# A change to a kernel

A Trainium2 kernel in Tile. Each change is traced through the code before it is run; then its result is given, and at the end why.

## The inputs

From the reference program:

~~~python
D_MODEL = 1024
BATCH = 1
SEQ = 1024
DEPTH = 1
N_MIXERS = 2
N_A_LAYERS = (DEPTH + N_MIXERS - 1) // N_MIXERS
N_B_LAYERS = DEPTH // N_MIXERS
A_HEADS = D_MODEL // 128
A_HEAD_DIM = 128
A_V_DIM = 128
Q_RANK = 256
KV_RANK = 256
IDX_HEADS = 8
IDX_DIM = 64
TOPK_MAX = 256
Q_BLOCK = 128
A_IN = Q_RANK + KV_RANK + IDX_DIM + IDX_HEADS
NUM_BUCKETS = 32
MAX_DISTANCE = 128
G_HEADS = 4
G_KD = D_MODEL // 2
G_VD = D_MODEL
G_DK = G_KD // G_HEADS
G_DV = G_VD // G_HEADS
G_RANK = 16
GATE_TAU = 16.0
CHUNK = 64
B_IN = 2 * G_KD + 2 * G_VD + G_RANK
D_FF = 2816
CONV_WIDTH = 3
EPS = 1e-6
kernel_name = "hybrid_dsa_gla_convffn"
_drawn_inputs = setup_inputs
def setup_inputs(seed: int = 0) -> dict:
    key = jax.random.key(seed)
    ks = iter(jax.random.split(key, 40))
    f32 = jnp.float32
    def w(shape, fan_in):
        return jax.random.normal(next(ks), shape, f32) * fan_in ** -0.5
    def gain(shape):
        return 1.0 + 0.05 * jax.random.normal(next(ks), shape, f32)
    def small(shape, s=0.02):
        return s * jax.random.normal(next(ks), shape, f32)
    nA, nB = N_A_LAYERS, N_B_LAYERS
    return {
        "x": jax.random.normal(next(ks), (BATCH, SEQ, D_MODEL), f32),
        "c": jax.random.normal(next(ks), (BATCH, D_MODEL), f32),
        "rel_bias": small((NUM_BUCKETS, A_HEADS), 0.2),
        "a_w_in": w((nA, D_MODEL, A_IN), D_MODEL),
        "a_g_cq": gain((nA, Q_RANK)),
        "a_g_ckv": gain((nA, KV_RANK)),
        "a_w_uq": w((nA, Q_RANK, A_HEADS * A_HEAD_DIM), Q_RANK),
        "a_w_uk": w((nA, A_HEADS, A_HEAD_DIM, KV_RANK), A_HEAD_DIM),
        "a_w_uv": w((nA, A_HEADS, KV_RANK, A_V_DIM), KV_RANK),
        "a_w_qi": w((nA, Q_RANK, IDX_HEADS * IDX_DIM), Q_RANK),
        "a_w_o": w((nA, A_HEADS * A_V_DIM, D_MODEL), A_HEADS * A_V_DIM),
        "b_w_in": w((nB, D_MODEL, B_IN), D_MODEL),
        "b_w_g2": w((nB, G_RANK, G_KD), G_RANK),
        "b_b_g": small((nB, G_KD)),
        "b_g_norm": gain((nB, G_VD)),
        "b_w_o": w((nB, G_VD, D_MODEL), G_VD),
        "ada_w": w((DEPTH, D_MODEL, 6 * D_MODEL), D_MODEL),
        "ada_b": small((DEPTH, 6 * D_MODEL)),
        "g_mix": gain((DEPTH, D_MODEL)),
        "g_ffn": gain((DEPTH, D_MODEL)),
        "f_w_in": w((DEPTH, D_MODEL, 2 * D_FF), D_MODEL),
        "f_conv_w": w((DEPTH, CONV_WIDTH, D_FF), CONV_WIDTH),
        "f_conv_b": small((DEPTH, D_FF)),
        "f_w_out": w((DEPTH, D_FF, D_MODEL), D_FF),
        "g_final": gain((D_MODEL,)),
    }
def setup_inputs(seed=0):
    import zlib
    import numpy as np
    out = dict(_drawn_inputs(seed))
    spreads = {}
    factors = {'rel_bias': 4.442, 'a_g_cq': 4.461, 'a_g_ckv': 3.092, 'g_mix': 3.35, 'f_conv_b': 6.658}
    for name, (base, spread) in spreads.items():
        noise = np.random.default_rng([zlib.crc32(name.encode()), seed]).standard_normal(out[name].shape)
        drawn = base * np.exp(spread * noise) if base else spread * noise
        out[name] = __import__('jax').numpy.asarray(drawn.astype(out[name].dtype))
    for name, factor in factors.items():
        out[name] = (out[name] * factor).astype(out[name].dtype)
    return out
~~~

## The kernel

This version passes the check below. Parts that the changes do not touch are left out, as marked.

~~~python
import heapq
import math
from contextlib import ExitStack
import numpy as np
import concourse.bass as bass
import concourse.tile as tile
from concourse import mybir
F = mybir.dt.float32
R = mybir.dt.float32r
U = mybir.dt.uint32
BF = mybir.dt.bfloat16
AF = mybir.ActivationFunctionType
OP = mybir.AluOpType
T, D, P = 1024, 1024, 128
NT, KD = T // P, D // P
H, HD, RANK = 8, 128, 256
IH, ID = 8, 64
A_IN = 584
NSEL = 256
DFF = 2816
NF = DFF // P
EPS = 1e-6
MASKED = -1.0e30
NEAR = 2 * P
NSLOT = 35
PASSES = 5
FILL_A = 4
FILL_1 = (3, 8, 13, 18, 23, 28)
FILL_2 = (0, 2, 4, 6, 8, 10)
SPLIT = 6
LAGS = ((0, 0), (1, 2), (2, 3), (3, 4))
STEPS_D = (0, 2, 4, 6, 8, 10, 12, 14, 16, 18)
STEEP = 2.0 ** 26
TOPK_STEPS = 26
ADA_AT, ADA_STEP = 10, 0.9
ON_ACT = (5, 7)
WO_AT = (24, 32, 38, 41, 44, 46, 48, 49)
I32 = mybir.dt.int32
LATER = (1.5, 3.0, 1.5)
LEAD = 2
D_LAG = 3
APART = 5
END_DVE = {(1, 0), (1, 1), (3, 0), (3, 1), (5, 0), (5, 1), (7, 1)}
END_LATER = (0.6, 1.9, 0.9, 1.4)
LOAD_AT = (3, 3)
FO_AT = (2, 4, 7)
def body(ctx, tc, a):
    nc = tc.nc
    pe, act, dve, pool = nc.tensor, nc.scalar, nc.vector, nc.gpsimd
    const = ctx.enter_context(tc.tile_pool(name="const", bufs=1))
    big_pool = ctx.enter_context(tc.tile_pool(name="big", bufs=2))
    slots = ctx.enter_context(tc.tile_pool(name="slots", bufs=NSLOT))
    dram = ctx.enter_context(tc.tile_pool(name="dram", bufs=1, space=bass.MemoryType.DRAM))
    ctx.enter_context(tc.manual_schedule())
    psum_ctx = ctx.enter_context(ExitStack())
    psum = psum_ctx.enter_context(tc.tile_pool(name="psum", bufs=4, space=bass.MemoryType.PSUM))
    def big(shape, dt, name):
        return big_pool.tile(shape, dt, name=name, tag="big")
    def slot(shape, dt, name):
        return slots.tile(shape, dt, name=name, tag="slot")
    def bank2(name):
        return psum.tile([P, 1024], F, name=name, tag="ps")
    def col(n, name, dt=F):
        return const.tile([P, n], dt, name=name)
    def cyc(n, name, bufs, dt=F):
        return const.tile([P, n], dt, name=name, tag=name, bufs=bufs)
    def split(dst_h, dst_l, src, low):
        act.copy(dst_h, src)
        low.tensor_tensor(dst_l, src, dst_h.bitcast(F), op=OP.subtract)
    def three(out, lh, ll, rh, rl, first, last):
        pe.matmul(out, lh, rh, start=first, stop=False)
        pe.matmul(out, lh, rl, start=False, stop=False)
        pe.matmul(out, ll, rh, start=False, stop=last)
    def pipelined(units, order):
        depth = max(lag for _, lag in order)
        for r in range(len(units) + depth):
            for s, lag in order:
                if 0 <= r - lag < len(units):
                    units[r - lag][s]()
    small = const.tile([P, 8 + 48 + 16 + 4 + 22 * 4 + 6 + 8], F, name="small")
    nc.sync.dma_start(small, a["small"])
    c_t = small[:, 0:8]
    adab = small[:, 8:56]
    gmix = small[:, 56:64]
    gffn = small[:, 64:72]
    gcq = small[:, 72:74]
    gckv = small[:, 74:76]
    convw = small[:, 76:142]
    convb = small[:, 142:164]
    zval = small[:, 164:170]
    iota8 = small[:, 170:178]
    ident = const.tile([P, P], F, name="ident")
    nc.sync.dma_start(ident, a["ident"])
    misc, misc_end = slot([P, 1024], F, "misc"), [0]
    def mis(n, dt=F):
        o = misc_end[0]
        misc_end[0] = o + n
        v = misc[:, o:o + n]
        return v if dt == F else v.bitcast(dt)
    tri = mis(P)
    ones = const.tile([P, P], F, name="ones")
    pool.memset(ones, 1.0)
    mhalf = col(1, "mhalf")
    pool.memset(mhalf, -0.5)
    cond = col(8, "cond")
    act.activation(cond, c_t, AF.Silu)
    def ada_load(m, k):
        w = slot([P, 1024], F, f"ada{m}_{k}")
        nc.sync.dma_start(w, a["ada_w"][k * P:(k + 1) * P, m * D:(m + 1) * D])
        return w
    def ada_step(acc, w, k):
        if k == 0:
            dve.tensor_scalar(acc, w, cond[:, 0:1], None, op0=OP.mult)
        else:
            dve.scalar_tensor_tensor(acc, w, cond[:, k:k + 1], acc, op0=OP.mult, op1=OP.add)
    def ada_cols(acc, m, name):
        ps = bank2("adac")
        for k in range(KD):
            pe.matmul(ps[:, k:k + 1], acc[:, k * P:(k + 1) * P], ones[:, 0:1], start=True, stop=True)
        out = col(8, name)
        dve.tensor_tensor(out, ps[:, 0:8], adab[:, m * 8:(m + 1) * 8], op=OP.add)
        return out
    def ada_row(acc, m, name):
        row = slot([P, 1024], F, name)
        nc.sync.dma_start(row, bass.AP(tensor=a["ada_b"].tensor, offset=a["ada_b"].offset + m * D,
                                       ap=[[0, P], [1, D]]))
        ps = bank2("adar")
        for j in range(2):
            pe.matmul(ps[:, j * 512:(j + 1) * 512], ones, acc[:, j * 512:(j + 1) * 512], start=True, stop=True)
        dve.tensor_tensor(row, ps, row, op=OP.add)
        return row
    def ada_all(m):
        acc = slot([P, 1024], F, f"acc{m}")
        for k in range(KD):
            ada_step(acc, ada_load(m, k), k)
        return acc
    ada = {}
    def ada_piece(m, k):
        if k == 0:
            ada[m] = slot([P, 1024], F, f"acc{m}")
        ada_step(ada[m], ada_load(m, k), k)
    def rstd(ss, n, width, name):
        t = cyc(width, name, 4)
        dve.tensor_scalar(t, ss, 1.0 / n, EPS, op0=OP.mult, op1=OP.add)
        r = cyc(width, name + "r", 4)
        pool.tensor_tensor(r, t, mhalf.to_broadcast([P, width]), op=OP.pow)
        return r
    def bc(cols):
        return cols[:, :, None].to_broadcast([P, cols.shape[-1], P])
    def norm(src):
        ss = cyc(1, "ss", 4)
        xn = slot([P, 1024], F, "xn")
        act.activation(xn, src, AF.Square, accum_out=ss)
        rs = rstd(ss, D, 1, "rx")
        dve.tensor_scalar(xn, src, rs, None, op0=OP.mult)
        return xn
    def modulate_t(xn, amul, shift, out_h, out_l, low):
        ps = bank2("xt")
        for k in range(KD):
            pe.transpose(ps[:, k * P:(k + 1) * P], xn[:, k * P:(k + 1) * P], ident)
        t = slot([P, KD, P], F, "ht")
        dve.tensor_tensor(t, ps.rearrange("p (k t) -> p k t", k=KD), bc(amul), op=OP.mult)
        dve.tensor_tensor(t, t, bc(shift), op=OP.add)
        split(out_h, out_l, t, low)
    x_in, xns, hts = {}, {}, {}
    def load_x(t):
        x_in[t] = slot([P, 1024], F, f"x{t}")
        nc.sync.dma_start(x_in[t], a["x"][t * P:(t + 1) * P, :])
    def to_ht(t):
        ps = bank2("xt")
        for k in range(KD):
            pe.transpose(ps[:, k * P:(k + 1) * P], xns[t][:, k * P:(k + 1) * P], ident)
        hts[t] = slot([P, KD, P], R, "h_h"), slot([P, KD, P], R, "h_l")
        split(*hts[t], ps.rearrange("p (k t) -> p k t", k=KD), dve)
    load_x(0)
    load_x(1)
    acc_sc = slot([P, 1024], F, "acc1")
    ada_w = [ada_load(1, k) for k in range(KD)]
    win = [slot([P, A_IN], F, f"win{k}") for k in range(KD)]
    for k in range(KD):
        nc.sync.dma_start(win[k], a["a_w_in"][k * P:(k + 1) * P, :])
    nc.sync.dma_start(tri, a["tri"])
    load_x(2)
    load_x(3)
    xns[0] = norm(x_in[0])
    xns[1] = norm(x_in[1])
    to_ht(0)
    to_ht(1)
    for k in range(KD):
        ada_step(acc_sc, ada_w[k], k)
    sc_m = ada_cols(acc_sc, 1, "sc_m")
# ... lines 192 to 195 left out
    for k in range(KD):
        act.activation(win_h[:, k], win[k], AF.Copy, scale=a_m[:, k:k + 1])
        dve.scalar_tensor_tensor(win_l[:, k], win[k], a_m[:, k:k + 1], win_h[:, k].bitcast(F),
                                 op0=OP.mult, op1=OP.subtract)
    acc_sh = slot([P, 1024], F, "acc0")
    sh_row = slot([P, A_IN], F, "shrow")
    def shift_row():
        sh_m = ada_cols(acc_sh, 0, "sh_m")
        part = slot([P, A_IN], F, "part")
        for k in range(KD):
            if k == 0:
                dve.tensor_scalar(part, win[k], sh_m[:, 0:1], None, op0=OP.mult)
            else:
                dve.scalar_tensor_tensor(part, win[k], sh_m[:, k:k + 1], part, op0=OP.mult, op1=OP.add)
        return part
    def shift_row2(part):
        ps = bank2("shr")
        pe.matmul(ps[:, 0:256], ones, part[:, 0:256], start=True, stop=True)
        pe.matmul(ps[:, 512:840], ones, part[:, 256:584], start=True, stop=True)
        act.copy(sh_row[:, 0:256], ps[:, 0:256])
        act.copy(sh_row[:, 256:584], ps[:, 512:840])
    cq_h, cq_l, ck_h, ck_l = {}, {}, {}, {}
    ki_h = slot([P, 1024], R, "kih")
    ki_l = slot([P, 1024], R, "kil")
# ... lines 220 to 223 left out
    def a_mm(t):
        h_h, h_l = hts[t]
        ps_a[t] = ps = bank2("win")
        for o0, c0, n in ((0, 0, 256), (512, 256, 328)):
            for k in range(KD):
                three(ps[:, o0:o0 + n], h_h[:, k], h_l[:, k], win_h[:, k, c0:c0 + n], win_l[:, k, c0:c0 + n],
                      k == 0, k == KD - 1)
    raws = {}
    def a_raw(t):
        ps = ps_a[t]
        raws[t] = raw = slot([P, A_IN], F, "raw")
        if t < 4:
            act.copy(raw[:, 0:256], ps[:, 0:256])
            act.copy(raw[:, 256:584], ps[:, 512:840])
        else:
            dve.tensor_tensor(raw[:, 0:256], ps[:, 0:256], sh_row[:, 0:256], op=OP.add)
            dve.tensor_tensor(raw[:, 256:584], ps[:, 512:840], sh_row[:, 256:584], op=OP.add)
    def a_norm(t):
        raw = raws[t]
        ss = cyc(2, "ss2", 4)
        cn_a[t] = cn = slot([P, 640], F, "cn")
        if t < 4:
# ... lines 246 to 248 left out
        rs = rstd(ss, RANK, 2, "rc")
        act.copy(cn[:, 512:640].rearrange("p (r j) -> p r j", r=2),
                 raw[:, None, 512:576].to_broadcast([P, 2, ID]))
        dve.tensor_scalar(cn[:, 0:256], raw[:, 0:256], rs[:, 0:1], None, op0=OP.mult)
        dve.tensor_scalar(cn[:, 256:512], raw[:, 256:512], rs[:, 1:2], None, op0=OP.mult)
        wi = cyc(IH, "wi", 2)
        dve.tensor_scalar(wi, raw[:, 576:584], c_w, None, op0=OP.mult)
        dve.scalar_tensor_tensor(w_abs[:, t], wi, -1.0, wi, op0=OP.mult, op1=OP.max)
        dve.tensor_scalar(w_sgn[:, t], wi, 0.0, 2.0, op0=OP.is_ge, op1=OP.mult)
        dve.tensor_scalar(w_sgn[:, t], w_sgn[:, t], -1.0, None, op0=OP.add)
    def a_ct(t):
        cn = cn_a[t]
        hf, o = divmod(t, 4)
        if o == 0:
            for d, nm in ((cq_h, "cqh"), (cq_l, "cql"), (ck_h, "ckh"), (ck_l, "ckl")):
                d[hf] = slot([P, 2, 512], R, f"{nm}{hf}")
        pt = bank2("ct")
        for j in range(5):
            pe.transpose(pt[:, j * P:(j + 1) * P], cn[:, j * P:(j + 1) * P], ident)
        cs = slot([P, 4, P], F, "cs")
        for j, g in ((0, gcq), (2, gckv)):
            dve.tensor_tensor(cs[:, j:j + 2], pt[:, j * P:(j + 2) * P].rearrange("p (k t) -> p k t", k=2),
                              bc(g), op=OP.mult)
        sl = slice(o * P, (o + 1) * P)
        split(cq_h[hf][:, :, sl], cq_l[hf][:, :, sl], cs[:, 0:2], dve)
        split(ck_h[hf][:, :, sl], ck_l[hf][:, :, sl], cs[:, 2:4], dve)
        ts = slice(t * P, (t + 1) * P)
        act.copy(ki_h[:, ts], pt[:, 512:640])
        dve.tensor_tensor(ki_l[:, ts], pt[:, 512:640], ki_h[:, ts].bitcast(F), op=OP.subtract)
    def load_w2(src, c0, name):
        w = slot([P, 2, 512], F, name)
        nc.sync.dma_start(w, src.rearrange("(k p) n -> p k n", p=P)[:, :, c0:c0 + 512])
        wh = slot([P, 2, 512], R, name + "h")
        wl = slot([P, 2, 512], R, name + "l")
        split(wh, wl, w, pool)
        return wh, wl
    w_now = {}
    def prep(key):
        name, g = key
        w_now[key] = load_w2(a[name], g * 512, f"{name}{g}")
    wq = []
    def early():
        wq.extend(load_w2(a["a_w_qi"], 0, "wqi"))
        prep(("w_uv", 0))
        prep(("w_uv", 1))
# ... lines 294 to 296 left out
    def a_in(t):
        if t < NT:
            xns[t] = norm(x_in[t])
# ... lines 300 to 321 left out
    a_raw(3)
    shift_row2(part)
    to_ht(6)
    a_in(7)
    a_norm(0)
    a_mm(5)
    a_norm(1)
    to_ht(7)
    a_raw(4)
    a_ct(0)
    a_norm(2)
    a_mm(6)
    early()
    a_ct(1)
    a_norm(3)
    a_raw(5)
    a_norm(4)
    a_ct(2)
    a_mm(7)
    a_ct(3)
    a_norm(5)
    a_raw(6)
    kt = big([P, H, T], F, "kt")
    vv = big([P, NT, H * HD], F, "vv")
    wq_h, wq_l = wq
    def unit_kq(name, g, h, dst, ch, cl, scale):
        wh, wl = w_now[name, g]
        ps = bank2("kp")
        for hf in range(2):
            for k in range(2):
                three(ps[:, hf * 512:(hf + 1) * 512], wh[:, k, h * P:(h + 1) * P], wl[:, k, h * P:(h + 1) * P],
                      ch[hf][:, k], cl[hf][:, k], k == 0, k == 1)
        if scale:
            act.activation(dst, ps, AF.Copy, scale=scale)
        else:
            act.copy(dst, ps)
    def unit_v(g, t):
        wh, wl = w_now["w_uv", g]
        ps = bank2("vp")
        for j in range(2):
            hf, o = divmod(t + j, 4)
            for k in range(2):
                sl = slice(o * P, (o + 1) * P)
                three(ps[:, j * 512:(j + 1) * 512], ck_h[hf][:, k, sl], ck_l[hf][:, k, sl],
                      wh[:, k], wl[:, k], k == 0, k == 1)
        act.copy(vv[:, t:t + 2, g * 512:(g + 1) * 512], ps.rearrange("p (j n) -> p j n", j=2))
    qt = {}
    fill = []
    for t0 in (0, 4):
        for g in range(2):
            for t in (t0, t0 + 2):
                fill.append((("w_uv", g), lambda g=g, t=t: unit_v(g, t)))
    for g in range(2):
        for h in range(4):
            fill.append((("w_ukt", g), lambda g=g, h=h: unit_kq("w_ukt", g, h, kt[:, 4 * g + h], ck_h, ck_l, None)))
    for g in range(2):
        for h in range(4):
            fill.append((("w_uq", g), lambda g=g, h=h: unit_kq("w_uq", g, h, qt[4 * g + h], cq_h, cq_l, HD ** -0.5)))
    keys = [("w_uv", 0), ("w_uv", 1), ("w_ukt", 0), ("w_ukt", 1), ("w_uq", 0), ("w_uq", 1)]
    def run_fill():
        key, f = fill.pop(0)
        f()
        i = keys.index(key)
        if all(k != key for k, _ in fill) and i + 3 < len(keys):
            prep(keys[i + 3])
    qi = [slot([P, 1024], R, f"qi{h}") for h in range(IH)]
    def q_idx(hf):
        t0 = 256 if hf == 0 else 0
        for j in range(4):
            ps = bank2("qi")
            ta, tb = qi[2 * j], qi[2 * j + 1]
            o = ps[:, t0:512]
            for k in range(2):
                three(o, wq_h[:, k, j * P:(j + 1) * P], wq_l[:, k, j * P:(j + 1) * P],
                      cq_h[hf][:, k, t0:], cq_l[hf][:, k, t0:], k == 0, k == 1)
            v = slice(hf * 512 + t0, hf * 512 + 512)
            act.copy(ta[0:64, v], o[0:64])
            act.copy(tb[64:128, v], o[64:128])
            dve.tensor_tensor(ta[64:128, v], o[0:64], ta[0:64, v].bitcast(F), op=OP.subtract)
            dve.tensor_tensor(tb[0:64, v], o[64:128], tb[64:128, v].bitcast(F), op=OP.subtract)
    relb = slot([32, H], F, "relb")
    nc.sync.dma_start(relb, a["rel_bias"])
    oneh = slot([32, 384], F, "oneh")
    nc.sync.dma_start(oneh, a["onehot"])
    ps = bank2("rb")
    pe.matmul(ps[0:H, 0:384], relb, oneh, start=True, stop=True)
    line = slot([H, 384], F, "line")
    act.copy(line, ps[0:H, 0:384])
    skew = dram.tile([H, P, 384], F, name="skew")
    nc.sync.dma_start(skew, line[:, None, :].to_broadcast([H, P, 384]))
    a_ct(4)
    q_idx(0)
    a_norm(6)
    a_raw(7)
    a_ct(5)
    run_fill()
    a_norm(7)
    run_fill()
    a_ct(6)
    run_fill()
    a_ct(7)
    run_fill()
    prep(("w_ukt", 0))
    q_idx(1)
    order = slot([P, 1024], F, "order")
    nc.sync.dma_start(order, bass.AP(tensor=a["order"].tensor, offset=a["order"].offset, ap=[[0, P], [1, T]]))
    score = {}
    def b_unit(t, h):
        n = (t + 1) * P
        n2 = max(n - 512, 256) if n > 512 else 0
        sc = score[t]
        ps = bank2("ix")
        q = qi[h][:, t * P:(t + 1) * P]
        for c0, w in ((0, min(n, 512)), (512, n2)):
            if w:
                pe.matmul(ps[:, c0:c0 + w], q, ki_h[:, c0:c0 + w], start=True, stop=False)
                pe.matmul(ps[:, c0:c0 + w], q, ki_l[:, c0:c0 + w], start=False, stop=True)
        rl = slot([P, 1024], F, "rl")
        act.activation(rl[:, :n], ps[:, :n], AF.Relu, scale=w_abs[:, t, h:h + 1])
        dve.scalar_tensor_tensor(sc[:, :n], rl[:, :n], w_sgn[:, t, h:h + 1], (sc if h else order)[:, :n],
                                 op0=OP.mult, op1=OP.add)
        if h == IH - 1:
            dve.tensor_tensor(sc[:, t * P:n], sc[:, t * P:n], tri, op=OP.add)
    def b_pair(t):
        score[t] = slot([P, 1024], F, f"score{t}")
        score[t + 1] = slot([P, 1024], F, f"score{t + 1}")
        return [lambda h=h, u=u: b_unit(u, h) for h in range(IH) for u in (t, t + 1)]
    def exact(tiles, thr):
        m = len(tiles)
# ... lines 451 to 457 left out
        def count(op, lim):
            for i, t in enumerate(tiles):
                n = (t + 1) * P
                s = lim if isinstance(lim, float) else lim[:, i:i + 1]
                dve.tensor_scalar(eq[:, :n], score[t][:, :n], s, 0.0, op0=op, op1=OP.add,
                                  accum_out=cnt[:, i:i + 1])
# ... lines 464 to 483 left out
    def topk(tiles, passes):
# ... lines 485 to 495 left out
        pool.tensor_scalar(sd, mv[:, :, 1], 1e-30, None, op0=OP.add)
        pool.tensor_tensor(sd, sd, half.to_broadcast([P, m]), op=OP.pow)
        pt = mis(2 * m).rearrange("p (two m) -> p two m", two=2)
        lo = mis(2 * m).rearrange("p (two m) -> p two m", two=2)
        hi = mis(2 * m).rearrange("p (two m) -> p two m", two=2)
        thr, cnt = pt[:, 0], pt[:, 1]
        t1 = mis(m)
        nthr = mis(m)
# ... lines 504 to 534 left out
        def wide(mask):
            return mask[:, None, :].to_broadcast([P, 2, m])
# ... lines 537 to 584 left out
        tot = const.tile([1, 1], F, name="tk_tot", tag="tk_tot")
        pool.tensor_reduce(out=tot, in_=bads, axis=mybir.AxisListType.C, op=OP.add)
        toti = const.tile([1, 1], I32, name="tk_toti", tag="tk_toti")
# ... lines 588 to 598 left out
    o_sb = {}
    po_t = {}
    rsum_t = {}
    mns, near = {}, []
    def load_near():
        for i in range(2):
            near.append(slot([P, 4, NEAR], F, f"near{i}"))
            nc.sync.dma_start(near[i], bass.AP(tensor=skew.tensor, offset=skew.offset + 4 * i * P * 384 + 127,
                                               ap=[[383, P], [P * 384, 4], [1, NEAR]]))
    def make_mn(t, i):
        mns[t, i] = mn = slot([P, 4, NEAR], F, "mn")
        nb = near[i]
        if t < 2:
            if t == 1:
                pool.tensor_copy(mn[:, :, :P], nb[:, :, :P])
            j0 = 0 if t == 0 else P
            pool.tensor_tensor(mn[:, :, j0:j0 + P], nb[:, :, P:], tri[:, None, :].to_broadcast([P, 4, P]), op=OP.add)
        else:
            n = (t + 1) * P
            pool.tensor_tensor(mn, nb, score[t][:, None, n - NEAR:n].to_broadcast([P, 4, NEAR]), op=OP.add)
    def small_d(h):
        st = {}
        at = ((0, 0, P), (1, P, 2 * P))
        def qk():
            st["ps"] = ps = bank2("sm")
            for t, c0, n in at:
                pe.matmul(ps[:, c0:c0 + n], qt[h][:, t * P:t * P + P], kt[:, h, 0:n], start=True, stop=True)
            st["lg"] = lg = slot([P, 1024], F, "lg")
            mx = cyc(2, "mx", 4)
            st["rs"] = rs = cyc(4, "rsm", 4)
            for t, c0, n in at:
                dve.tensor_tensor_reduce(out=lg[:, c0:c0 + n], in0=ps[:, c0:c0 + n],
                                         in1=mns[t, h // 4][:, h % 4, :n], scale=-1.0,
                                         scalar=3.0e38, op0=OP.add, op1=OP.min, accum_out=mx[:, t:t + 1])
            for t, c0, n in at:
                act.activation(lg[:, c0:c0 + n], lg[:, c0:c0 + n], AF.Exp, bias=mx[:, t:t + 1], scale=-1.0,
                               accum_out=rs[:, t:t + 1])
            if h == 0:
                for t in range(2):
                    o_sb[t] = slot([P, H, HD], F, f"o{t}")
        def tr():
            for k in range(3):
                pe.transpose(st["ps"][:, 512 + k * P:512 + (k + 1) * P], st["lg"][:, k * P:(k + 1) * P], ident)
            act.copy(st["lg"][:, 512:896], st["ps"][:, 512:896])
            dve.reciprocal(st["rs"][:, 2:4], st["rs"][:, 0:2])
        def pv():
            for t, c0, n in at:
                po = st["ps"][:, t * P:t * P + HD]
                for k in range(t + 1):
                    pe.matmul(po, st["lg"][:, 512 + c0 + k * P:512 + c0 + (k + 1) * P],
                              vv[:, k, h * HD:(h + 1) * HD], start=k == 0, stop=k == t)
                act.activation(o_sb[t][:, h], po, AF.Copy, scale=st["rs"][:, 2 + t:3 + t])
        return qk, tr, pv
    def interleave(work, gen, steps, first=0):
        done = 0
        for i, f in enumerate(work):
            f()
            while gen is not None and done < (i + 1 - first) * steps / (len(work) - first):
                done += 1
                if next(gen, 0) == 0:
                    gen = None
        return gen
    def drain(gen):
        if gen is not None:
            for _ in gen:
                pass
    smalls = [small_d(h) for h in range(H)]
    def emit(h, stage):
        return [smalls[h][stage]] if 0 <= h < H else []
    def with_fills(work, at):
        out = []
        for i, f in enumerate(work):
            out += [f] + [run_fill] * at.count(i)
        return out
    for f in with_fills(b_pair(2) + b_pair(4), FILL_1):
        f()
# ... lines 675 to 677 left out
    def make_small():
        for h in range(H):
            qt[h] = slot([P, T], F, f"q{h}")
        load_near()
        for t in range(2):
            for i in range(2):
                make_mn(t, i)
# ... lines 685 to 691 left out
    def stages_d(t, h):
        n = (t + 1) * P
        nn = min(n, NEAR)
        far = n - nn
        st = {}
        def qk():
            pl = bank2("l")
            for c0 in range(0, n, 512):
                w = min(512, n - c0)
                pe.matmul(pl[:, c0:c0 + w], qt[h][:, t * P:(t + 1) * P], kt[:, h, c0:c0 + w], start=True, stop=True)
            mn = mns[t, h // 4][:, h % 4]
            lg = slot([P, 1024], F, "lg")
            st["lg"] = lg
            mx = cyc(2, "mx", 4)
            dve.tensor_tensor_reduce(out=lg[:, far:n], in0=pl[:, far:n], in1=mn[:, :nn], scale=-1.0, scalar=3.0e38,
                                     op0=OP.add, op1=OP.min, accum_out=mx[:, 0:1])
            m = mx[:, 0:1]
            if far:
                dve.tensor_tensor_reduce(out=lg[:, :far], in0=pl[:, :far], in1=score[t][:, :far], scale=-1.0,
                                         scalar=mx[:, 0:1], op0=OP.add, op1=OP.min, accum_out=mx[:, 1:2])
                m = mx[:, 1:2]
            if h == 0:
                rsum_t[t] = cyc(H, "rsum", 4)
            act.activation(lg[:, :n], lg[:, :n], AF.Exp, bias=m, scale=-1.0, accum_out=rsum_t[t][:, h:h + 1])
        def tr():
            lg = st["lg"]
            pt = bank2("pt")
            for k in range(t + 1):
                pe.transpose(pt[:, k * P:(k + 1) * P], lg[:, k * P:(k + 1) * P], ident)
            st["p"] = slot([P, 1024], F, "ptb")
            act.copy(st["p"][:, :n], pt[:, :n])
        def pv():
            if h == 0:
                po_t[t] = bank2("o")
            po = po_t[t]
            for k in range(t + 1):
                pe.matmul(po[:, h * HD:(h + 1) * HD], st["p"][:, k * P:(k + 1) * P], vv[:, k, h * HD:(h + 1) * HD],
                          start=k == 0, stop=k == t)
        def fin():
            if h == H - 1:
                po = po_t[t]
                rinv = cyc(H, "rinv", 2)
                dve.reciprocal(rinv, rsum_t[t])
                o_sb[t] = slot([P, H, HD], F, f"o{t}")
                dve.tensor_tensor(o_sb[t], po.rearrange("p (h v) -> p h v", h=H),
                                  rinv[:, :, None].to_broadcast([P, H, HD]), op=OP.mult)
        return [qk, tr, pv, fin]
    units = [stages_d(t, h) for t in range(2, NT) for h in range(H)]
    wo = []
    def prep_wo(gt_m):
        k = len(wo)
        w = slot([P, 1024], F, f"wo{k}")
        nc.sync.dma_start(w, a["w_o"][k * P:(k + 1) * P, :])
        pool.tensor_tensor(w, w, gt_m, op=OP.mult)
        wh = slot([P, 1024], R, f"woh{k}")
        wl = slot([P, 1024], R, f"wol{k}")
        split(wh, wl, w, pool)
        wo.append((wh, wl))
    side = {}
    def at(r, f):
        side.setdefault(r, []).append(f)
    r = ADA_AT
    for m, nm in ((2, "gt_m"), (3, "sh_f"), (4, "sc_f"), (5, "gt_f")):
        for k in range(KD):
            at(int(r), lambda m=m, k=k: ada_piece(m, k))
            r += ADA_STEP
        done = ada_row if m in (2, 5) else ada_cols
        at(int(r) + 3, lambda m=m, nm=nm, done=done: ada.__setitem__(nm, done(ada[m], m, nm)))
    for r in WO_AT:
        at(r, lambda: prep_wo(ada["gt_m"]))
    for t in range(NT):
        for i in range(2):
            if t >= 2:
# ... lines 765 to 786 left out
    def load_xr(t):
        x_r[t] = slot([P, 1024], F, f"xr{t}")
        nc.sync.dma_start(x_r[t], a["x"][t * P:(t + 1) * P, :])
    def w0(t):
        if t == 0:
            load_xr(0)
        if t + 1 < NT:
            load_xr(t + 1)
        pt = bank2("ot")
        for k in range(KD):
            pe.transpose(pt[:, k * P:(k + 1) * P], o_sb[t][:, k], ident)
        o_h = slot([P, KD, P], R, "o_h")
        o_l = slot([P, KD, P], R, "o_l")
        ost[t] = o_h, o_l
        split(o_h, o_l, pt.rearrange("p (k t) -> p k t", k=KD), dve)
    def w1(t):
        o_h, o_l = ost[t]
        ps = bank2("wo")
        for j in range(2):
            js = slice(j * 512, (j + 1) * 512)
            for k in range(KD):
                three(ps[:, js], o_h[:, k], o_l[:, k], wo[k][0][:, js], wo[k][1][:, js], k == 0, k == KD - 1)
        x1[t] = x_r[t]
        dve.tensor_tensor(x1[t], ps, x_r[t], op=OP.add)
        xn1[t] = norm(x1[t])
    comb = {}
    def comb_big(names):
        t = big([P, 4, 4, 512], R, "comb")
        for i, nm in enumerate(names):
            h, l = t[:, 2 * i], t[:, 2 * i + 1]
            comb[nm] = (lambda k, h=h: h[:, k]), (lambda k, l=l: l[:, k]), h, l
    def w2a(t, halves):
        hf, o = divmod(t, 4)
        hm[t] = g = slot([P, KD, P], F, f"hm{t}")
        for k in range(KD):
            pe.transpose(halves[k // 4][:, k % 4], xn1[t][:, k * P:(k + 1) * P], ident)
        for i in range(2):
            ks = slice(4 * i, 4 * i + 4)
            dve.tensor_tensor(g[:, ks], halves[i], bc(ada["a_f"][:, ks]), op=OP.mult)
        dve.tensor_tensor(g, g, bc(sh_f), op=OP.add)
    def w2b(t):
        hf, o = divmod(t, 4)
        g = hm[t]
        plain, other = ("b11", "s4") if hf == 0 else ("b22", "s3")
        sl = slice(o * P, (o + 1) * P)
        base = g[:, 4 * hf:4 * hf + 4]
        ph, plo = comb[plain][2][:, :, sl], comb[plain][3][:, :, sl]
        act.copy(ph, base)
        oh, olo = comb[other][2][:, :, sl], comb[other][3][:, :, sl]
        diff = slot([P, 4, P], F, "diff")
        dve.tensor_tensor(diff, g[:, 4 - 4 * hf:8 - 4 * hf], base, op=OP.subtract)
        act.copy(oh, diff)
        pool.tensor_tensor(plo, base, ph.bitcast(F), op=OP.subtract)
        pool.tensor_tensor(olo, diff, oh.bitcast(F), op=OP.subtract)
    raw, pair, fo = {}, {}, {}
    def load_up(c, j):
        raw[c, j] = w = slot([P, 2, 4, P], F, f"fw{c}_{j}")
        nc.sync.dma_start(w, a["f_w_in"][c, :, j].rearrange("p (h k m) -> p h k m", h=2, k=4))
    def blk(n, k):
        return n, k
    prods = [
        (blk(1, 1), None, None, "s4"),
# ... lines 849 to 856 left out
    def prep_sum(c, i):
        b0, b1, op, _ = prods[i]
        pair[c, i] = None
        if b1 is None:
            wsum[c, i] = raw[c, b0[0]][:, b0[1]]
        else:
            wsum[c, i] = ring[:, nsum[0] % 2]
            nsum[0] += 1
            pool.tensor_tensor(wsum[c, i], raw[c, b0[0]][:, b0[1]], raw[c, b1[0]][:, b1[1]], op=op)
    def prep_split(c, i):
        if (c, i) not in pair:
            prep_sum(c, i)
        pair[c, i] = w = slot([P, 2, 4, P], R, f"pr{c}_{i}")
        split(w[:, 0], w[:, 1], wsum[c, i], pool)
    def load_down(c):
        fo[c] = [slot([P, 1024], F, f"fo{c}")]
        nc.sync.dma_start(fo[c][0], a["f_w_out"][c * P:(c + 1) * P, :])
    def scale_down(c):
        pool.tensor_tensor(fo[c][0], fo[c][0], ada["gt_f"], op=OP.mult)
    def prep_down(c):
        w = fo[c][0]
        wh = slot([P, 1024], R, f"foh{c}")
        wl = slot([P, 1024], R, f"fol{c}")
        split(wh, wl, w, pool)
        fo[c] = wh, wl
    ut, vt, st, gs, bank_of = {}, {}, {}, {}, {}
    def bank(name):
        return banks.tile([P, 512], F, name=name, tag="bk")
    def product(c, i):
        bank_of[c, i] = ps = bank(f"m{i}")
        w = pair[c, i]
        rh, rl = comb[prods[i][3]][:2]
        for k in range(4):
            three(ps, w[:, 0, k], w[:, 1, k], rh(k), rl(k), k == 0, k == 3)
    lo_t, hi_t = slice(0, 512), slice(512, 1024)
    def after(c, i):
        m = bank_of.get((c, i))
        if i == 1:
            vt[c] = slot([P, T], F, "v")
            act.copy(vt[c][:, hi_t], m)
            dve.tensor_tensor(vt[c][:, lo_t], bank_of[c, 0], vt[c][:, hi_t], op=OP.add)
        elif i == 2:
            ut[c] = slot([P, T], F, "u")
            act.copy(ut[c][:, lo_t], m)
        elif i == 3:
            u, v = ut[c], vt[c]
# ... lines 903 to 908 left out
        elif i == 5:
            u = ut[c]
            dve.tensor_tensor(u[:, lo_t], m, u[:, lo_t], op=OP.add)
            cw = [convw[:, j * NF + c:j * NF + c + 1] for j in range(3)]
            st[c] = s = slot([P, T], F, "conv")
            act.activation(s, u, AF.Identity, bias=convb[:, c:c + 1], scale=cw[2])
            def taps():
                dve.scalar_tensor_tensor(s[:, 1:], u[:, :T - 1], cw[1], s[:, 1:], op0=OP.mult, op1=OP.add)
                dve.scalar_tensor_tensor(s[:, 2:], u[:, :T - 2], cw[0], s[:, 2:], op0=OP.mult, op1=OP.add)
                act.activation(s, s, AF.Gelu)
            later(LATER[0], taps)
        elif i == 6:
            v = vt[c]
            dve.tensor_tensor(v[:, hi_t], m, v[:, hi_t], op=OP.add)
            def gate():
                s = st[c]
                dve.tensor_tensor(s, s, v, op=OP.mult)
                g_h = slot([P, T], R, "g_h")
                act.copy(g_h, s)
                def low():
                    g_l = slot([P, T], R, "g_l")
                    dve.tensor_tensor(g_l, s, g_h.bitcast(F), op=OP.subtract)
                    gs[c] = g_h, g_l
                later(LATER[2], low)
            later(LATER[1], gate)
    def down_unit(cs, t, j):
        ps = bank("dn")
        js = slice(j * 512, (j + 1) * 512)
        tt = slice(t * P, (t + 1) * P)
        for c in cs:
            three(ps, gs[c][0][:, tt], gs[c][1][:, tt], fo[c][0][:, js], fo[c][1][:, js], c == cs[0], c == cs[-1])
        dve.tensor_tensor(x1[t][:, js], ps, x1[t][:, js], op=OP.add)
    clock, events, serial = [0.0], [], [0]
    def later(dt, f):
        serial[0] += 1
        heapq.heappush(events, (clock[0] + dt, serial[0], f))
    def on_pe(dur, f):
        while events and events[0][0] <= clock[0]:
            heapq.heappop(events)[2]()
        f()
        clock[0] += dur
    fin = {}
    def square(t, j):
        if j == 0:
            fin[t] = slot([P, 1024], F, "y"), slot([P, 1024], F, "sq"), cyc(2, "ss2", 4), cyc(2, "rc", 4), cyc(2, "rcr", 4)
        y, sq, ss, m, _ = fin[t]
        js = slice(j * 512, (j + 1) * 512)
        act.activation(sq[:, js], x1[t][:, js], AF.Square, scale=D ** -0.5, accum_out=ss[:, j:j + 1])
        if (t, j) not in END_DVE:
            pool.tensor_tensor(y[:, js], x1[t][:, js], gfin[:, js], op=OP.mult)
    def finish(t):
        y, _, ss, m, rs = fin[t]
        pool.tensor_scalar(m[:, 0:1], ss[:, 0:1], ss[:, 1:2], EPS, op0=OP.add, op1=OP.add)
        pool.tensor_tensor(rs[:, 0:1], m[:, 0:1], mhalf, op=OP.pow)
        def scale():
            whole = t < NT - 1
            for js in [slice(0, D)] if whole else [slice(0, 512), slice(512, D)]:
                if (t, js.stop // 512 - 1) in END_DVE:
                    dve.scalar_tensor_tensor(y[:, js], x1[t][:, js], rs[:, 0:1], gfin[:, js], op0=OP.mult, op1=OP.mult)
                else:
                    act.activation(y[:, js], y[:, js], AF.Copy, scale=rs[:, 0:1])
                (nc.sync if whole or js.start else nc.scalar).dma_start(a["out"][t * P:(t + 1) * P, js], y[:, js])
        later(END_LATER[2 + t % 2], scale)
    comb_big(("b11", "s4"))
    comb_big(("b22", "s3"))
    for r in range(NT):
        w0(r)
        if r == NT - 2:
            load_up(0, 1)
        if r == NT - 1:
            ring = slot([P, 2, 4, P], F, "ring")
            prep_split(0, 0)
            prep_sum(0, 1)
            prep_split(0, 1)
        if r >= 1:
            w1(r - 1)
        if r >= 2:
            pt = bank2("xt").rearrange("p (i k t) -> p i k t", i=2, k=4)
            w2a(r - 2, [pt[:, 0], pt[:, 1]])
            w2b(r - 2)
    w1(NT - 1)
    psum_ctx.close()
    banks = ctx.enter_context(tc.tile_pool(name="banks", bufs=8, space=bass.MemoryType.PSUM))
    def two_banks():
        return [bank("xt").rearrange("p (k t) -> p k t", k=4) for _ in range(2)]
    sums = {}
    terms = {"s1": (0, 4), "s7": (4, 4), "s6": (0, 0)}
    def sum_tile(nm, o):
        if o == 0:
            sums[nm] = [slot([P, 2, 512], F, f"{nm}s{i}") for i in range(2)]
        sl = slice(o * P, (o + 1) * P)
        x, y = terms[nm]
        for i in range(2):
            dve.tensor_tensor(sums[nm][i][:, :, sl], hm[o][:, x + 2 * i:x + 2 * i + 2],
                              hm[4 + o][:, y + 2 * i:y + 2 * i + 2], op=OP.add)
    def sum_split(nm):
        h, lo = [], []
        for i in range(2):
            h.append(slot([P, 2, 512], R, f"{nm}h{i}"))
            lo.append(slot([P, 2, 512], R, f"{nm}l{i}"))
            act.copy(h[i], sums[nm][i])
            dve.tensor_tensor(lo[i], sums[nm][i], h[i].bitcast(F), op=OP.subtract)
        comb[nm] = (lambda k: h[k // 2][:, k % 2]), (lambda k: lo[k // 2][:, k % 2])
    load_up(1, 1)
    w2a(NT - 2, two_banks())
    product(0, 0)
    load_up(0, 0)
# ... lines 1016 to 1023 left out
    product(0, 1)
    w2a(NT - 1, two_banks())
    product(1, 0)
    after(0, 1)
# ... lines 1028 to 1060 left out
    def run_plan(now):
        while plan and plan[0][0] <= now:
            _, _, f, arg = plan.pop(0)
            f(*arg)
    def steps(p):
        c, i = seq[p]
        q = p + LEAD
        for n in range(p, min(q + 2, len(seq))):
            if seq[n] not in summed:
                summed.add(seq[n])
                prep_sum(*seq[n])
        for n in range(p, min(q + 1, len(seq))):
            if seq[n] not in prepared:
                prepared.add(seq[n])
                prep_split(*seq[n])
        run_plan(7 * c + i)
# ... lines 1077 to 1089 left out
    gfin = slot([P, 1024], F, "gfin")
    nc.sync.dma_start(gfin, bass.AP(tensor=a["g_final"].tensor, offset=a["g_final"].offset, ap=[[0, P], [1, D]]))
    while nd < apart:
        on_pe(0.64, lambda: down_unit(downs[nd][:1], *downs[nd][1:]))
# ... lines 1094 to 1097 left out
    for t in range(NT):
        cs = [NF - 1] if t < APART else [NF - 2, NF - 1]
        for j in range(2):
            on_pe(0.64 * len(cs), lambda: down_unit(cs, t, j))
# ... lines 1102 to 1106 left out
def _constants():
    dist = 255 - np.arange(384)
    n = np.maximum(dist, 0)
    ratio = np.log(np.maximum(n, 1).astype(np.float32) / np.float32(16)) / np.float32(math.log(8.0))
    large = np.minimum(16 + (ratio * 16).astype(np.int32), 31)
    bucket = np.where(n < 16, n, large)
    hot = (np.arange(32)[:, None] == bucket[None, :]).astype(np.float32)
    hot[31] -= 1.0
    tri = np.where(np.arange(P)[None, :] > np.arange(P)[:, None], MASKED, 0.0).astype(np.float32)
    return {"ident": np.eye(P, dtype=np.float32), "tri": tri, "onehot": hot, "dens": _quantiles()[1],
            "order": (-1.2e-38 * (1 + np.arange(T))).astype(np.float32)}
def _quantiles():
    n = (np.arange(2, NT)[None, :] * P + np.arange(P)[:, None] + 1).astype(np.float64)
    lo, hi = np.full(n.shape, -6.0), np.full(n.shape, 6.0)
    erf = np.vectorize(math.erf)
    for _ in range(50):
        mid = (lo + hi) / 2
        above = 0.5 * (1 - erf(mid / math.sqrt(2.0))) * n > NSEL
        lo, hi = np.where(above, mid, lo), np.where(above, hi, mid)
    d = n * np.exp(-lo * lo / 2) / math.sqrt(2 * math.pi)
    return lo.astype(np.float32), d.astype(np.float32)
def _arrays(i):
    c = np.ascontiguousarray
    def cols(v, n):
        return v.reshape(n, P).T
    small = np.concatenate([
# ... lines 1133 to 1135 left out
        np.tile(np.arange(8, dtype=np.float32), (P, 1))], axis=1)
# ... lines 1137 to 1148 left out
def kernel(**inputs):
    import concourse.bacc as bacc
    from concourse.bass_utils import run_bass_kernel_spmd
    arrays = _arrays({k: np.asarray(v) for k, v in inputs.items()})
    nc = bacc.Bacc("TRN2", target_bir_lowering=False, num_devices=1)
    aps = {k: nc.dram_tensor(f"in_{k}", v.shape, mybir.dt.from_np(v.dtype), kind="ExternalInput").ap()
           for k, v in arrays.items()}
    aps["out"] = nc.dram_tensor("out_0", (T, D), F, kind="ExternalOutput").ap()
    with tile.TileContext(nc) as tc, ExitStack() as ctx:
        body(ctx, tc, aps)
    r = run_bass_kernel_spmd(nc, [{f"in_{k}": v for k, v in arrays.items()}], core_ids=[0])
    return r.results[0]["out_0"].reshape(1, T, D)
~~~

## The check

Each version is built for the chip and then run in the instruction-level simulator with its race detector on. The run must end, and the outputs must be finite and agree with the reference within bounds. A version can fail by a data race, a semaphore race, a deadlock, NaN or inf, wrong values, a read of memory that it has not written, or a refusal by the build. The simulator fills memory that was never written with NaN and refuses most reads of bytes that still belong to an earlier tile. Tile gives a tile its slot at its first write; tiles of one tag take their slots in the order in which the code first writes them, while other ready work may be reordered; a deadlock over slots is found when the kernel is built.

## Change 1, to the kernel above

~~~diff
--- before.py
+++ after.py
@@ -53,13 +53,15 @@
     dram = ctx.enter_context(tc.tile_pool(name="dram", bufs=1, space=bass.MemoryType.DRAM))
     ctx.enter_context(tc.manual_schedule())
     psum_ctx = ctx.enter_context(ExitStack())
-    psum = psum_ctx.enter_context(tc.tile_pool(name="psum", bufs=4, space=bass.MemoryType.PSUM))
+    psum = psum_ctx.enter_context(tc.tile_pool(name="psum", bufs=3, space=bass.MemoryType.PSUM))
     def big(shape, dt, name):
         return big_pool.tile(shape, dt, name=name, tag="big")
     def slot(shape, dt, name):
         return slots.tile(shape, dt, name=name, tag="slot")
     def bank2(name):
         return psum.tile([P, 1024], F, name=name, tag="ps")
+    def bank1(name):
+        return psum.tile([P, 512], F, name=name, tag="one", bufs=2)
     def col(n, name, dt=F):
         return const.tile([P, n], dt, name=name)
     def cyc(n, name, bufs, dt=F):
@@ -114,7 +116,7 @@
         else:
             dve.scalar_tensor_tensor(acc, w, cond[:, k:k + 1], acc, op0=OP.mult, op1=OP.add)
     def ada_cols(acc, m, name):
-        ps = bank2("adac")
+        ps = bank1("adac")
         for k in range(KD):
             pe.matmul(ps[:, k:k + 1], acc[:, k * P:(k + 1) * P], ones[:, 0:1], start=True, stop=True)
         out = col(8, name)
@@ -154,14 +156,6 @@
         rs = rstd(ss, D, 1, "rx")
         dve.tensor_scalar(xn, src, rs, None, op0=OP.mult)
         return xn
-    def modulate_t(xn, amul, shift, out_h, out_l, low):
-        ps = bank2("xt")
-        for k in range(KD):
-            pe.transpose(ps[:, k * P:(k + 1) * P], xn[:, k * P:(k + 1) * P], ident)
-        t = slot([P, KD, P], F, "ht")
-        dve.tensor_tensor(t, ps.rearrange("p (k t) -> p k t", k=KD), bc(amul), op=OP.mult)
-        dve.tensor_tensor(t, t, bc(shift), op=OP.add)
-        split(out_h, out_l, t, low)
     x_in, xns, hts = {}, {}, {}
     def load_x(t):
         x_in[t] = slot([P, 1024], F, f"x{t}")
@@ -346,25 +340,25 @@
     wq_h, wq_l = wq
     def unit_kq(name, g, h, dst, ch, cl, scale):
         wh, wl = w_now[name, g]
-        ps = bank2("kp")
         for hf in range(2):
+            ps = bank1("kp")
             for k in range(2):
-                three(ps[:, hf * 512:(hf + 1) * 512], wh[:, k, h * P:(h + 1) * P], wl[:, k, h * P:(h + 1) * P],
+                three(ps, wh[:, k, h * P:(h + 1) * P], wl[:, k, h * P:(h + 1) * P],
                       ch[hf][:, k], cl[hf][:, k], k == 0, k == 1)
-        if scale:
-            act.activation(dst, ps, AF.Copy, scale=scale)
-        else:
-            act.copy(dst, ps)
+            half_t = dst[:, hf * 512:(hf + 1) * 512]
+            if scale:
+                act.activation(half_t, ps, AF.Copy, scale=scale)
+            else:
+                act.copy(half_t, ps)
     def unit_v(g, t):
         wh, wl = w_now["w_uv", g]
-        ps = bank2("vp")
-        for j in range(2):
-            hf, o = divmod(t + j, 4)
+        for u in (t, t + 1):
+            ps = bank1("vp")
+            hf, o = divmod(u, 4)
             for k in range(2):
                 sl = slice(o * P, (o + 1) * P)
-                three(ps[:, j * 512:(j + 1) * 512], ck_h[hf][:, k, sl], ck_l[hf][:, k, sl],
-                      wh[:, k], wl[:, k], k == 0, k == 1)
-        act.copy(vv[:, t:t + 2, g * 512:(g + 1) * 512], ps.rearrange("p (j n) -> p j n", j=2))
+                three(ps, ck_h[hf][:, k, sl], ck_l[hf][:, k, sl], wh[:, k], wl[:, k], k == 0, k == 1)
+            act.copy(vv[:, u, g * 512:(g + 1) * 512], ps)
     qt = {}
     fill = []
     for t0 in (0, 4):
@@ -388,7 +382,7 @@
     def q_idx(hf):
         t0 = 256 if hf == 0 else 0
         for j in range(4):
-            ps = bank2("qi")
+            ps = bank1("qi")
             ta, tb = qi[2 * j], qi[2 * j + 1]
             o = ps[:, t0:512]
             for k in range(2):
@@ -403,7 +397,7 @@
     nc.sync.dma_start(relb, a["rel_bias"])
     oneh = slot([32, 384], F, "oneh")
     nc.sync.dma_start(oneh, a["onehot"])
-    ps = bank2("rb")
+    ps = bank1("rb")
     pe.matmul(ps[0:H, 0:384], relb, oneh, start=True, stop=True)
     line = slot([H, 384], F, "line")
     act.copy(line, ps[0:H, 0:384])
@@ -721,20 +715,21 @@
             st["p"] = slot([P, 1024], F, "ptb")
             act.copy(st["p"][:, :n], pt[:, :n])
         def pv():
-            if h == 0:
-                po_t[t] = bank2("o")
-            po = po_t[t]
+            if h % 4 == 0:
+                po_t[t, h // 4] = bank1("o")
+            po = po_t[t, h // 4][:, h % 4 * HD:(h % 4 + 1) * HD]
             for k in range(t + 1):
-                pe.matmul(po[:, h * HD:(h + 1) * HD], st["p"][:, k * P:(k + 1) * P], vv[:, k, h * HD:(h + 1) * HD],
+                pe.matmul(po, st["p"][:, k * P:(k + 1) * P], vv[:, k, h * HD:(h + 1) * HD],
                           start=k == 0, stop=k == t)
         def fin():
-            if h == H - 1:
-                po = po_t[t]
-                rinv = cyc(H, "rinv", 2)
-                dve.reciprocal(rinv, rsum_t[t])
+            if h == 0:
                 o_sb[t] = slot([P, H, HD], F, f"o{t}")
-                dve.tensor_tensor(o_sb[t], po.rearrange("p (h v) -> p h v", h=H),
-                                  rinv[:, :, None].to_broadcast([P, H, HD]), op=OP.mult)
+            if h % 4 == 3:
+                h4 = slice(h - 3, h + 1)
+                rinv = cyc(4, "rinv", 4)
+                dve.reciprocal(rinv, rsum_t[t][:, h4])
+                dve.tensor_tensor(o_sb[t][:, h4], po_t[t, h // 4].rearrange("p (h v) -> p h v", h=4),
+                                  rinv[:, :, None].to_broadcast([P, 4, HD]), op=OP.mult)
         return [qk, tr, pv, fin]
     units = [stages_d(t, h) for t in range(2, NT) for h in range(H)]
     wo = []
@@ -983,8 +978,7 @@
         if r >= 1:
             w1(r - 1)
         if r >= 2:
-            pt = bank2("xt").rearrange("p (i k t) -> p i k t", i=2, k=4)
-            w2a(r - 2, [pt[:, 0], pt[:, 1]])
+            w2a(r - 2, [bank1("xt").rearrange("p (k t) -> p k t", k=4) for _ in range(2)])
             w2b(r - 2)
     w1(NT - 1)
     psum_ctx.close()
~~~

### Trace

1. The diff, in order.
 - `psum` pool: `bufs=4` becomes `bufs=3` for tag "ps" ([P,1024] F, 4 KiB, two banks each). A new `bank1` uses tag "one", [P,512] F, 2 KiB, `bufs=2`.
 - `ada_cols`: from "ps" to "one", columns 0 to 7.
 - `modulate_t` removed.
 - `unit_kq`: one "one" tile per half; evacuation per half into `dst[:, hf*512:...]`.
 - `unit_v`: one "one" tile per token tile; evacuation into `vv[:, u, ...]`.
 - `q_idx` and the `rb` product: to "one".
 - `stages_d.pv` and `fin`: the output accumulator becomes two "one" tiles per t, four heads each; `rinv` becomes [P,4] with 4 buffers; `o_sb[t]` is created at h == 0.
 - Main tail loop: `w2a` takes two "one" tiles instead of halves of a "ps" tile.

2. PSUM space. Tag "ps": 3 × 2 = 6 banks. Tag "one": 2 × 1 = 2 banks. The total is 8 banks of 2 KiB, 16 KiB per partition, exactly what the Trainium skill gives for PSUM. `banks` with 8 slots opens only after `psum_ctx.close()`, as before. The space fits.

3. Removed function. `modulate_t` has no call in the printed lines; `to_ht` and `w2a` do its kind of work. Some lines are left out (192 to 195, 300 to 321, 675 to 677, 685 to 691, 765 to 786), so a call there cannot be excluded by print alone. Its arguments `amul, shift, out_h, out_l` match a path that `to_ht` with folded weights (`win_h` scaled by `a_m`) replaced. It looks dead.

4. `ada_cols`. Eight matmuls write `ps[:, k:k+1]`, each start=True, stop=True, in one bank. Each start clears bits over the bank but not data, and no later matmul adds to an earlier column. `ps[:, 0:8]` is read afterwards. Values stand.

5. `unit_kq`. For hf=0: `bank1("kp")`, k=0 and 1, six matmuls, first start at k=0, last stop at k=1, N=512, one bank. Then `half_t = dst[:, 0:512]`. `dst` is `kt[:, 4*g+h]`, shape [P,1024], or `qt[4g+h]`, [P,T]. Both halves together cover 1024 columns. `ch[1]` is made in `a_ct(4)`; the first w_ukt unit is fill index 8, run in FILL_1 after `a_ct(7)`. Closed.
 `qt[...]` is looked up when the lambda runs; creation at `make_small` is untouched.

6. `unit_v`. t=0: u=0 gives hf=0,o=0; u=1 gives o=1. t=6: u=6 gives hf=1,o=2; u=7 gives o=3. The destination `vv[:, u, g*512:(g+1)*512]` is [P,512], as is `ps`. Same coverage as before. The first four fill units need `ck[0]` only, all filled by `a_ct(3)`; the order in fill is unchanged.

7. `q_idx`. `o = ps[:, t0:512]` lies inside a 512-wide tile: columns 256..511 for hf=0, 0..511 for hf=1. The reads `o[0:64]` and `o[64:128]` are in range. Act and dve both read one bank, and dve reads `ta[0:64, v]`, act's result, so each pair has a data dependency. The second act copy against the first dve operation is on different quadrants (64..127 versus 0..63), and Tile tracks banks between engines in any case. `rb`: `ps[0:H, 0:384]` is 384 columns, inside 512. Closed.

8. The attention accumulator. `po_t[t, h//4]` is created at h=0 and h=4; `po` is columns (h%4)*128. Heads 0..3 fill 0..511. Each head's group starts and stops before the next starts, since `pv` for one head issues all its matmuls in a row. Head 1's start clears the bank's bits, not head 0's finished data. Closed.
 `fin` at h=3: `h4 = slice(0,4)`, at h=7 `slice(4,8)`. `rsum_t[t]` is [P,8]; at h=3 columns 0..3 must be written. `qk` of h writes column h, and `fin` of unit 3 follows `qk` of unit 3 by lag. `po_t[...]` rearranged is [P,4,128]; `rinv[:, :, None]` broadcast gives [P,4,128]. `o_sb[t][:, h4]` is [P,4,128]. Shapes agree.

9. Does `o_sb[t]` at h == 0 alter slot order? Its `slot(...)` call moves earlier, but the slot is taken at its first write, now at h=3's `fin` instead of h=7's. Question: does holding one of 35 slots four units longer make a slot deadlock? The extension is four units for one tile at a time, t=2..7, while `lg`, `ptb`, `mn`, `ada` pieces and `wo` tiles pass. The side schedule in this phase: from r=10, 32 ada pieces at 0.9 step end near r=39, then `prep_wo` at 24..49, two kept slots each, 16 by r=49. Standing, among others: `score` tiles of remaining t, 8 `qt`, 16 wo, `o_sb` up to 8. Near the end (t=7, units 40..47): 8 q, 16 wo, 7 or 8 o, 1 score, two `mn`, `lg`/`ptb` in flight about 4, and at most one unfinished acc or the two rows: about 39 before frees.

10. That count exceeds 35, so the constants need resolving. The passing code holds `o_sb[7]` only at the end, when `qt` tiles have been retired head by head: q0..q6 see their last read at t=7. At unit 43 (t=7,h=3) `fin` comes at r about 47. By then `qk` of heads 0..6 is done, so about seven q tiles are free. WO_AT places 6 of 8 `prep_wo` by r=46, giving 12 slots, with others at 48 and 49. So standing at r=47: 12 wo, 1 q, 8 o, 1 score, 1 mn, a few lg and ptb, gt_m and gt_f rows: about 30. At t=6 (unit 35, r about 39): 8 q, at most 6 wo slots, 7 o, 2 scores, up to 4 mn, lg/ptb 4, ada acc plus loads 2 to 4. This is about 34, tight, but a full pool alone is a delay: a tile waits for the first release.

11. Is a wait ever circular? A blocked `o_sb` write at h=3 waits on a slot freed by an earlier user. The earlier-ordered users include `lg`, `ptb`, ada weights, the older of them released by instructions issued before it, unless a long-lived tile must yield. Testing it: at r=38 the passing code already holds 8 q, 6 wo plus one raw w, 6 o, scores 6 and 7, `mns[6, 1]` and the t=7 masks. The new early o at r=41 gives 6 q, 8 wo plus one w, 7 o, with score 6 and `mns[6, 1]` dead since `qk` of unit 39: one more from q, wo and o, two fewer from score and masks. At r=31 to 32 the sum is 8 + 4 + 1 + 6, two below r=38, with one more score. At r=48 it is 0 q + 14 + 1 + 8, two above, but with no later score or mask. The rough totals of steps 9 and 10 were upper guesses; no new printed peak appears. The left-out lines keep a residue of doubt.

12. Tag "one" order. LAGS gives qk at r, tr at r-2, pv at r-3, fin at r-4. At one round `pv` of h=4 takes the second tile, then `fin` of h=3 reads the first. Both slots are live there, and the release comes from a `fin` whose inputs do not need a third tile. An `ada_cols` placed before takes the free slot and its dve add follows its matmuls directly; placed after, it takes the tile just released. For t to t+1, `pv(t+1,0)` coincides with `fin(t,7)`, and (t,0) was released four rounds earlier. No cycle.

13. Tag "ps" with 3. `small_d` keeps one tile over qk, tr and pv. With one-step lags, heads h, h-1, h-2 are live: three, and pv of h-2 frees one before the next qk. The driver lines 685 to 691 are left out, so the exact lags cannot be read. Fills now use "one", so a fill between them asks nothing of "ps". `l`, `pt`, `ix`, `ot`, `wo`, `win`, `ct` are each drained by instructions close behind; `a_mm` tiles wait for `a_raw`: `a_mm(6)` precedes `a_raw(5)`, so win 5 and 6 are live and `a_ct(1)` between takes a third, released at once. `a_mm(7)` follows `a_raw(5)`, so win 6 and 7 are live and `a_ct(3)` takes the third. At `a_mm(5)`, win 4 may be live and `to_ht(7)` is the third. Fits exactly three.

14. `w2a` tail: `halves[k//4][:, k%4]` on two "one" tiles, transposes 0..3 and 4..7, each read by its own multiply. The next round's pair waits for those reads. Closed.

15. Forecast: bank sums, shapes and group starts hold, and live "ps" tiles in the printed part reach three and no more. The riskiest access is `pv` of h=4 taking the second "one" tile while `fin` of h=3 is pending, closed by that `fin` needing no new PSUM tile. The leftover risk is a deadlock from the unseen small-head driver or the slot pool. A pass is expected.

Verdict before the run: it passes the check (chance of passing: 80 in 100).

### Result

The version passed the check.

## Why change 1 passed

A near version read memory that it had not written, or went out of bounds:

~~~text
RuntimeError: Attempt to read data for psum tensor o_2728 (id: 156) accessed memory that's potentially conflicting with
  - kp_2221 (line 64, 
~~~

From that version to this one:

~~~diff
--- before.py
+++ after.py
@@ -717,6 +717,6 @@
         def pv():
             if h % 4 == 0:
-                po_t[t] = bank1("o")
-            po = po_t[t][:, h % 4 * HD:(h % 4 + 1) * HD]
+                po_t[t, h // 4] = bank1("o")
+            po = po_t[t, h // 4][:, h % 4 * HD:(h % 4 + 1) * HD]
             for k in range(t + 1):
                 pe.matmul(po, st["p"][:, k * P:(k + 1) * P], vv[:, k, h * HD:(h + 1) * HD],
@@ -729,5 +729,5 @@
                 rinv = cyc(4, "rinv", 4)
                 dve.reciprocal(rinv, rsum_t[t][:, h4])
-                dve.tensor_tensor(o_sb[t][:, h4], po_t[t].rearrange("p (h v) -> p h v", h=4),
+                dve.tensor_tensor(o_sb[t][:, h4], po_t[t, h // 4].rearrange("p (h v) -> p h v", h=4),
                                   rinv[:, :, None].to_broadcast([P, 4, HD]), op=OP.mult)
         return [qk, tr, pv, fin]
~~~

The output accumulator could most easily have broken. It was one two-bank tile per `t`; it is now two one-bank tiles of tag "one" (`bufs=2`). With LAGS `((0, 0), (1, 2), (2, 3), (3, 4))`, `pv` of a head is issued one round before its `fin`, and within a round `pv` comes first. So `pv` of h=4 creates the second tile before `fin` of h=3 has read the first.

The line that keeps them apart is `po_t[t, h // 4] = bank1("o")`: the key holds the half, and `fin` at h=3 reads `po_t[t, 0]`.

The near version stored `po_t[t] = bank1("o")`. At h=4 the name moved to the new tile, so `fin` of h=3 named a tile in which, by issue order, only head 4 was written. Its multiply reads all 512 columns; those of heads 5 to 7 were not yet this tile's. The message fits: reading `o_2728` met bytes still belonging to `kp_2221`, an earlier tile of the same tag. That the reader was this multiply is likely; the message does not name it.

The rule is from the code (a Python name rebound before its reader) plus the checker's stale-bytes refusal.

On a chip. No chip run of this version is shown, and a pass in the simulator leaves that open.

The trace in hindsight. The forecast was right. Steps 8 and 12 decided it: tiles keyed by half, and "Both slots are live there" while `fin` of h=3 is pending. Step 15 closed that access by slot need alone; the key in step 8 is the other half of the reason.

Step 13's order agrees with the printed calls: `a_raw(6)` comes after `a_mm(7)` and `a_ct(3)`, and `a_raw(4)` after `a_mm(5)` and `to_ht(7)`. Two details before it are off: the last ada piece of step 9 falls at r=37, not near 39, and at r=47 `qk` of head 7 is issued before `fin` of unit 43, so step 10 counts one q tile too many there.

Steps 9 to 11 rest on rough sums, 3, 11 and 13 partly on left-out lines. The pass settles the slot and "ps" deadlock doubts for the build.

To carry over. When one accumulator tile is split into several in a software-pipelined loop, check that the dictionary key names the part, because a later stage may read the old part after the next is created.
